# A change to a kernel

A Trainium2 kernel in raw Bass. Each change is traced through the code before it is run; then its result is given, and at the end why.

## The inputs

From the reference program:

~~~python
D_MODEL = 1024
BATCH = 1
SEQ = 256
DEPTH = 2
CHUNK = 64
N_META = 16
SB_HEADS = 8
SB_HEAD_DIM = 64
SB_WIDTH = SB_HEADS * SB_HEAD_DIM
CONV_CH = D_MODEL // 2
CONV_K = 31
D_FF = 2816
Q_BLOCK = 128
NORM_EPS = 1e-6
LN_EPS = 1e-5
IN_SIZES = [SB_WIDTH, SB_WIDTH, SB_WIDTH, CONV_CH, CONV_CH, D_MODEL, D_MODEL]
IN_SPLITS = [int(s) for s in np.cumsum(IN_SIZES)[:-1]]
IN_WIDTH = int(sum(IN_SIZES))
N_MIXERS = 4
RMS_EPS = 1e-6
D_FF_2 = ((8 * D_MODEL // 3 + 255) // 256) * 256
DA_HEAD_DIM = 64
DA_HEADS = D_MODEL // (2 * DA_HEAD_DIM)
DA_QBLOCK = 128
RT_HEADS = 4
RT_KEY_DIM = D_MODEL // RT_HEADS
RT_VAL_DIM = 2 * RT_KEY_DIM
RT_CHUNK = 128
SG_WIDTH = 3 * D_MODEL
SG_GROUPS = 8
SG_CHUNK = 128
LRU_WIDTH = ((4 * D_MODEL // 3 + 255) // 256) * 256
LRU_BLOCK = 128
LRU_BLOCKS = LRU_WIDTH // LRU_BLOCK
CONV_WIDTH = 4
RG_C = 8.0
_drawn_inputs = setup_inputs
def setup_inputs(seed=0):
    out = dict(first_inputs(seed))
    for name, value in second_inputs(seed + 1).items():
        if name != "x":
            out[name + "_2"] = value
    return out
def setup_inputs(seed=0):
    import zlib
    import numpy as np
    out = dict(_drawn_inputs(seed))
    spreads = {}
    factors = {'ffn1_norm_2': 3.791,
     'ffn2_norm_2': 5.923,
     'da_q_gain_2': 4.668,
     'da_k_gain_2': 5.247,
     'da_subln_2': 10.688,
     'rt_subln_2': 58.0}
    for name, (base, spread) in spreads.items():
        noise = np.random.default_rng([zlib.crc32(name.encode()), seed]).standard_normal(out[name].shape)
        drawn = base * np.exp(spread * noise) if base else spread * noise
        out[name] = __import__('jax').numpy.asarray(drawn.astype(out[name].dtype))
    for name, factor in factors.items():
        out[name] = (out[name] * factor).astype(out[name].dtype)
    return out
~~~

## The kernel

This version passes the check below. Parts that the changes do not touch are left out, as marked.

~~~python
import math
from contextlib import ExitStack
import numpy as np
import concourse.bass as bass
from concourse import mybir
D = 1024
KD = D // 128
META = 16
SEQ = 256
T = META + SEQ
FF = 2816
FT = FF // 128
# ... lines 13 to 15 left out
RING = 4
CONV_K = 31
CH = 4
SB_HEADS = 8
DA_HEADS = 8
RT_HEADS = 4
# ... lines 22 to 38 left out
        out.append(dict(P=p, P8=p8, P11=p11, A=a, F=f))
# ... lines 40 to 57 left out
PLACE = list(range(12, 20)) + list(range(4, 12)) + list(range(0, 4)) + list(range(20, 36))
A_SLOT, B_SLOT, V_SLOT, Q_SLOT, K_SLOT, G_SLOT = 12, 16, 0, 4, 8, 20
CPAD = CONV_K - 1
TAPS_AT = 5
def build(nc, w8, w11, xT, small, cst, lam, outT):
# ... lines 63 to 68 left out
    with ctx:
# ... lines 70 to 74 left out
        whi = sb("whi", [128, RING, K11], f32r)
        wlo = sb("wlo", [128, RING, K11], f32r)
# ... lines 77 to 83 left out
        rms_eps, ln_eps, one = (epsilons[:, i:i + 1] for i in range(3))
# ... lines 85 to 124 left out
        with ExitStack() as area:
# ... lines 126 to 146 left out
            dy_hi = sb("dy_hi", [128, DA_HEADS, SEQ], f32r, area)
            dy_lo = sb("dy_lo", [128, DA_HEADS, SEQ], f32r, area)
        with ExitStack() as area:
            rdist = sb("rdist", [128, 384], f32, area)
# ... lines 151 to 156 left out
            rdec = sb("rdec", [128, 384], f32, area)
# ... lines 158 to 160 left out
            ro = sb("ro", [128, 16, SEQ], f32, area)
            rosq = sb("rosq", [128, 4, SEQ], f32, area)
            rro = sb("rro", [128, SEQ], f32, area)
            rg = sb("rg", [128, 2, SEQ], f32, area)
            rsg = sb("rsg", [128, 2, SEQ], f32, area)
            rp = sb("rp", [128, 2, SEQ], f32, area)
            ry_hi = sb("ry_hi", [128, 16, SEQ], f32r, area)
            ry_lo = sb("ry_lo", [128, 16, SEQ], f32r, area)
        bank = [ctx.enter_context(nc.psum_tensor(f"bank{i}", [128, 512], f32)) for i in range(8)]
        NORM = bank[7]
        raw_loaded = [sem(f"raw_loaded{i}") for i in range(RING)]
        hi_ready, lo_ready, panel_used = sem("hi_ready"), sem("lo_ready"), sem("panel_used")
        a_evac = sem("a_evac")
        h_done, u_hi_ready, u_ready = sem("h_done"), sem("u_hi_ready"), sem("u_ready")
# ... lines 175 to 180 left out
        lam_step, lam_exp, table_loaded, stored = (sem(s) for s in ("lam_step", "lam_exp", "table_loaded", "stored"))
# ... lines 182 to 186 left out
        r2_log, d_ro_log, d_rq_log, r_ro_log = (
# ... lines 188 to 205 left out
        d_osum, d_ro_done, d_on_done, d_y_hi, d_y_ready = (
# ... lines 207 to 209 left out
        r_dec, r_at_done, r_at_hi, r_at_ready, r_av_full, r_o_done = (
            sem(s) for s in ("r_dec", "r_at_done", "r_at_hi", "r_at_ready", "r_av_full", "r_o_done"))
        r_osq, r_osum, r_ro_done, r_on_done = (sem(s) for s in ("r_osq", "r_osum", "r_ro_done", "r_on_done"))
        r_silu, r_p_done, r_y_hi, r_y_ready = (sem(s) for s in ("r_silu", "r_p_done", "r_y_hi", "r_y_ready"))
# ... lines 214 to 218 left out
        def products(pe, out, slot, k, x_hi, x_lo, first, last):
            w_h, w_l = whi[:, slot, k * 128:k * 128 + 128], wlo[:, slot, k * 128:k * 128 + 128]
            pe.matmul(out, w_h, x_hi, start=first, stop=False)
            pe.matmul(out, w_h, x_lo, start=False, stop=False)
            return pe.matmul(out, w_l, x_hi, start=False, stop=last)
        def act_split(act, n, it=0):
            if not isinstance(it, int) or n < PANELS:
                act.wait_ge(raw_loaded[n % RING], 16 * (n // RING + 1) + 16 * it)
                if n >= RING:
                    act.wait_ge(panel_used, n - RING + 1 + RING * it)
                act.activation(whi[:, n % RING, 0:COLS[n]], raw[:, n % RING, 0:COLS[n]],
                               ACT.Copy).then_inc(hi_ready, 1)
        def dve_split(dve, n, it=0):
            if not isinstance(it, int) or n < PANELS:
                dve.wait_ge(hi_ready, n + 1 + RING * it)
                dve.tensor_tensor(wlo[:, n % RING, 0:COLS[n]], raw[:, n % RING, 0:COLS[n]],
                                  whi[:, n % RING, 0:COLS[n]], ALU.subtract).then_inc(lo_ready, 1)
        def act_update(act, y, f):
            if y == FINAL or y == len(PHASES):
                return
            act.wait_ge(h_done, KD * y + f + 1)
            act.activation(u_hi[:, f, win(y)], h[:, f, win(y)], ACT.Copy,
                           scale=gain[:, y, f:f + 1]).then_inc(u_hi_ready, 1)
        def dve_update(dve, y, f):
            if y == FINAL or y == len(PHASES):
                return
            dve.wait_ge(u_hi_ready, u_base(y) + f + 1)
            dve.scalar_tensor_tensor(out=u_lo[:, f, win(y)], in0=h[:, f, win(y)],
                                     scalar=gain[:, y, f:f + 1], in1=u_hi[:, f, win(y)],
                                     op0=ALU.mult, op1=ALU.subtract).then_inc(u_ready, 1)
        def pool_update(pool, y):
            for f in range(KD):
                pool.wait_ge(h_done, KD * y + f + 1)
                if f == 0:
                    if y > 0:
                        pool.wait_ge(norm_full, y)
                    pool.tensor_tensor(ssq[:, win(y)], h[:, f, win(y)], h[:, f, win(y)],
                                       ALU.mult).then_inc(ssq_done, 1)
                else:
                    pool.wait_ge(ssq_done, KD * y + f)
                    pool.tensor_tensor(sq[:, win(y)], h[:, f, win(y)], h[:, f, win(y)],
                                       ALU.mult).then_inc(sq_done, 1)
# ... lines 261 to 266 stand in the diff
            pe.wait_ge(ssq_done, KD * (y + 1))
            pe.matmul(NORM[:, 0:width(y)], mean_d, ssq[:, win(y)],
                      start=True, stop=True).then_inc(norm_full, 1)
        def act_norm(act, y):
            act.preload_act_table_set(LN_EXP)
            act.wait_ge(norm_full, y + 1)
            act_rsqrt(act, R[:, win(y)], NORM[:, 0:width(y)], rms_eps, log_done, y + 1, R_ready)
        def act_rsqrt(act, out, src, eps, log_done, count, done):
            act.activation(out, src, ACT.Ln, bias=eps).then_inc(log_done, 1)
            act.wait_ge(log_done, count)
            act.activation(out, out, ACT.Exp, scale=-0.5).then_inc(done, 1)
        @block.sync
        def _(sp):
# ... lines 280 to 285 left out
            def panels(n0, count, src, d0, cols):
                def group(it, empty=False):
                    for j in range(RING):
                        n = n0 + j
                        if not empty:
                            sp.wait_ge(lo_ready, n - RING + 1 + RING * it)
                        sp.dma_start(raw[:, n % RING, 0:cols], src[d0 + j + RING * it, :, :])\
# ... lines 293 to 295 left out
                first = 1 if n0 == 0 else 0
                if first:
                    group(0, empty=True)
                with sp.Fori(first, count // RING) as it:
                    group(it)
            for y, kind in enumerate(PHASES):
# ... lines 302 to 315 left out
        def _(pe):
            def ffn(y):
                b, N, W = BASE[y], width(y), win(y)
                def gate_up(it, norm=False):
                    for j in range(RING):
# ... lines 321 to 324 left out
                        for k in range(KD):
# ... lines 326 to 329 left out
                            mm = products(pe, bank[g % 4][:, 0:N], n % RING, k, u_hi[:, k, W],
# ... lines 331 to 339 left out
            def out_proj(y, n0, per_tile, tiles, x, ready, count, N):
                group = RING // per_tile
                with pe.Fori(0, KD // group) as it:
                    for j in range(group):
                        pe.wait_ge(h_done, KD * (y + 1) + j - 1 + group * it)
                        for q in range(per_tile):
                            n = n0 + per_tile * j + q
                            pe.wait_ge(lo_ready, n + 1 + RING * it)
                            for k in range(tiles):
                                K, last = q * tiles + k, per_tile * tiles - 1
                                if j == 0 and K in (0, last - 1, last):
                                    pe.wait_ge(ready, count - (2 if K == 0 else last - K))
                                mm = products(pe, bank[4 + j % 2][:, 0:N], n % RING, k, *x(K),
                                              K == 0, K == last)
                            mm.then_inc(panel_used, 1)
            def mix(y, l):
                b = BASE[y]
                P, A = b["P"], b["A"]
                W2, N2 = win(y + 1), width(y + 1)
                flat = qk[:, :, :].rearrange("p a t -> p (a t)")
                def in_panel(j, it=0, cols=T):
                    pe.wait_ge(lo_ready, P + j + 1 + RING * it)
                    pe.wait_ge(a_evac, A + j - 3 + RING * it)
                    for k in range(KD):
                        if j == 0 and isinstance(it, int) and k in (0, KD - 2, KD - 1):
                            pe.wait_ge(u_ready, u_base(y) + (KD - 2 if k == 0 else k + 1))
                        mm = products(pe, bank[(A + j) % 4][:, 0:cols], (P + j) % RING, k, u_hi[:, k, T - cols:T],
                                      u_lo[:, k, T - cols:T], k == 0, k == KD - 1)
                    mm.then_inc(panel_used, 1)
                def scores(hd):
# ... lines 370 to 374 left out
                    for i, (s0, c0, w) in enumerate(S_TILES):
                        for n, (kt, qt) in enumerate(((0, 8), (0, 12), (4, 8))):
                            ks, qs = (kt + f) * T + s0, (qt + f) * T + s0
                            mm = pe.matmul(bank[6][:, c0:c0 + w], flat[rows, ks:ks + 128],
# ... lines 379 to 381 left out
                def transpose_v():
                    pe.wait_ge(a_evac, A + 20)
                    vf = proj[:, :, :].rearrange("p a t -> p (a t)")
                    for i, (bk, (s0, _, _)) in enumerate(zip((4, 5, 7), S_TILES)):
                        for f in range(4):
                            at = (V_SLOT + f) * T + s0
                            mm = pe.transpose(bank[bk][:, f * 128:f * 128 + 128], vf[:, at:at + 128], ident)
                        mm.then_inc(vt_full, 1)
                def suffix_sums(hd):
# ... lines 391 to 395 left out
                    for n, lk in enumerate((lk_hi, lk_lo)):
                        for i, (s0, c0, w) in enumerate(S_TILES):
                            for i2, (s2, c2, w2) in enumerate(S_TILES[i:]):
                                at = c0 + s2 - s0
                                mm = pe.matmul(bank[4][:, at:at + w2], (ones_r if i2 else tri_r)[:, :],
# ... lines 401 to 403 left out
                def weighted_values(hd):
# ... lines 405 to 410 left out
                    for i, (s0, c0, w) in enumerate(S_TILES):
                        for n, (vv, at) in enumerate(((v_hi, at_hi), (v_hi, at_lo), (v_lo, at_hi))):
                            mm = pe.matmul(bank[5][:, s0:T], vv[:, i, cols], at[:, hd % 2, c0:c0 + w],
                                           start=(i == 0 and n == 0), stop=(i == 2 and n == 2),
                                           skip_group_check=True)
# ... lines 416 to 438 left out
                for part in range(2):
                    x_hi, x_lo = ((ao_hi, ao_lo), (u_hi, u_lo))[part]
                    for p in range(4):
                        n = P + 36 + 4 * part + p
                        pe.wait_ge(lo_ready, n + 1)
# ... lines 444 to 448 left out
                        for ff in range(2):
                            g = A + 36 + 8 * part + 2 * p + ff
                            pe.wait_ge(a_evac, g - 3)
                            for k in range(4):
                                mm = products(pe, bank[g % 4][:, 0:N2], n % RING, 4 * ff + k, x_hi[:, k, W2],
                                              x_lo[:, k, W2], k == 0, k == 3)
                        mm.then_inc(panel_used, 1)
                        if part == 0 and p == 1:
                            pe.wait_ge(ysq_done, CH * (l + 1))
                            for c in range(CH):
                                mm = pe.matmul(bank[6][:, 0:N2], mean_512, cpad[:, c, CPAD:CPAD + N2],
                                               start=(c == 0), stop=(c == CH - 1))
                            mm.then_inc(var_full, 1)
                out_proj(y, P + 44, 1, KD, lambda k: (qk[:, k, W2], qk[:, KD + k, W2]), m_ready,
                         KD * (l + 1), N2)
            def in_panel2(y, j):
                b = BASE[y]
                pe.wait_ge(lo_ready, b["P"] + j + 1)
                pe.wait_ge(a_evac, b["A"] + j - 1)
                for k in range(KD):
                    if j == 0 and k in (0, KD - 2, KD - 1):
                        pe.wait_ge(u_ready, u_base(y) + (KD - 2 if k == 0 else k + 1))
                    mm = products(pe, bank[j % 2][:, 0:SEQ], (b["P"] + j) % RING, k, u_hi[:, k, META:T],
                                  u_lo[:, k, META:T], k == 0, k == KD - 1)
# ... lines 473 to 478 stand in the diff
                    if t == 0:
                        pe_norm(pe, y)
                    if t >= 3:
                        hd = t - 3
                        pe.wait_ge(d_T_ready, hd + 1)
                        if hd >= 1:
                            pe.wait_ge(d_o_done, hd)
                        for i, (c0, t0) in enumerate(((0, 0), (256, 128))):
                            for n, (vv, aa) in enumerate(((dv_hi, dT_hi), (dv_hi, dT_lo), (dv_lo, dT_hi))):
                                mm = pe.matmul(bank[3][:, t0:SEQ], vv[:, hd % 2, 128 * i:128 * i + 128],
                                               aa[:, c0:c0 + SEQ - t0], start=(i == 0 and n == 0),
                                               stop=(i == 1 and n == 2), skip_group_check=True)
                        mm.then_inc(d_av_full, 1)
                    if 1 <= t <= DA_HEADS:
                        pe.wait_ge(a_evac, b["A"] + 3 * t)
                        for i in range(2):
                            mm = pe.transpose(bank[2][:, 128 * i:128 * i + 128],
                                              dv[:, 128 * i:128 * i + 128], ident)
                        mm.then_inc(d_vt_full, 1)
                        pe.wait_ge(d_sq_done, 2 * t)
                        pe.matmul(bank[4][:, :], mean_64, dsq[:, :, :].rearrange("p a t -> p (a t)"),
# ... lines 500 to 511 stand in the diff
                        for dst, src in ((0, 0), (128, 128), (256, 256)):
                            mm = pe.transpose(bank[2][:, dst:dst + 128], da_[:, src:src + 128], ident)
                        mm.then_inc(d_t_full, 1)
                    if 1 <= t <= DA_HEADS:
                        hd = t - 1
                        pe.wait_ge(d_n_ready, hd + 1)
                        if hd >= 1:
                            pe.wait_ge(d_sc_done, 2 * hd)
                        for m in range(2):
                            rows = slice(64 * m, 64 * m + 64)
                            for i, (c0, w) in enumerate(((0, 128), (128, 256))):
                                for n, (qq, kk) in enumerate(((dn_hi, dn_hi), (dn_hi, dn_lo), (dn_lo, dn_hi))):
                                    mm = pe.matmul(bank[6 + m][:, c0:c0 + w],
                                                   qq[rows, 0, 128 * i:128 * i + 128], kk[rows, 1, 0:w],
# ... lines 526 to 533 stand in the diff
                    for c in range(8):
                        in_panel2(y, 8 * t + c)
                        if t == 0 and c == 0:
                            pe_norm(pe, y)
                        if not 1 <= t <= RT_HEADS:
                            continue
                        hd = t - 1
                        if c == 0:
                            pe.wait_ge(a_evac, b["A"] + 8 * t)
                            if hd >= 1:
                                pe.wait_ge(r_v_ready, 2 * hd)
                            for i in range(2):
                                for f in range(4):
                                    mm = pe.transpose(bank[2 + i][:, f * 128:f * 128 + 128],
                                                      rv[:, f, 128 * i:128 * i + 128], ident)
                                mm.then_inc(r_vt_full, 1)
                            pe.wait_ge(r_qk_ready, hd + 1)
                            if hd >= 1:
                                pe.wait_ge(r_at_done, hd)
                            p = hd % 2
                            for i, (s0, c0, w) in enumerate(((0, 0, 256), (128, 256, 128))):
                                for f in range(2):
                                    for n, (kk, qq) in enumerate(((rqk_hi, rqk_hi), (rqk_hi, rqk_lo), (rqk_lo, rqk_hi))):
                                        mm = pe.matmul(bank[6][:, c0:c0 + w], kk[:, p, 2 + f, s0:s0 + 128],
                                                       qq[:, p, f, s0:SEQ],
# ... lines 559 to 565 stand in the diff
                                pe.wait_ge(r_o_done, 2 * hd)
                            for f in range(4):
                                for i, (c0, t0) in enumerate(((0, 0), (256, 128))):
                                    for n, (vv, aa) in enumerate(((rv_hi, rat_hi), (rv_hi, rat_lo), (rv_lo, rat_hi))):
                                        at = 256 * (f % 2) + t0
                                        mm = pe.matmul(bank[4 + f // 2][:, at:at + SEQ - t0],
                                                       vv[:, i, f * 128:f * 128 + 128], aa[:, c0:c0 + SEQ - t0],
                                                       start=(f % 2 == 0 and i == 0 and n == 0),
                                                       stop=(i == 1 and n == 2), skip_group_check=True)
                            mm.then_inc(r_av_full, 1)
                        if c == 7:
                            pe.wait_ge(r_osq, hd + 1)
                            if hd >= 1:
                                pe.wait_ge(r_ro_done, hd)
                            for f in range(4):
                                mm = pe.matmul(bank[7][:, 0:SEQ], mean_512, rosq[:, f, :], start=(f == 0),
                                               stop=(f == 3))
                            mm.then_inc(r_osum, 1)
                out_proj(y, b["P"] + 48, 2, KD, lambda k: (ry_hi[:, k, :], ry_lo[:, k, :]), r_y_ready,
                         16, SEQ)
            layer = 0
            for y, kind in enumerate(PHASES):
                if kind == "ffn":
                    ffn(y)
                elif kind == "mix":
                    mix(y, layer)
                    layer += 1
                elif kind == "final":
                    pe_norm(pe, y)
                elif kind == "da":
# ... lines 596 to 599 left out
        def _(act):
# ... lines 601 to 604 left out
            for f in range(KD // 2):
                act_update(act, 0, f)
            act_split(act, 0)
            for f in range(KD // 2, KD):
                act_update(act, 0, f)
            for n in range(1, RING):
                act_split(act, n)
# ... lines 612 to 617 stand in the diff
            def ffn(y):
                b, W = BASE[y], win(y)
                act_norm(act, y)
                def pair(it):
                    for p in range(2):
                        f, g, F = 2 * it + p, b["A"] + 2 * p, b["F"] + p
                        act.wait_ge(a_evac, g + 1 + RING * it)
                        act.activation(sl[:, p, W], gt[:, p, W], ACT.Silu).then_inc(silu_done, 1)
                        act_split(act, b["P"] + 2 * p + RING, it)
                        act_split(act, b["P"] + 2 * p + 1 + RING, it)
                        act.wait_ge(prod_done, F + 1 + 2 * it)
                        act.activation(hid_hi[:, f, W], pr[:, p, W], ACT.Copy).then_inc(hid_hi_ready, 1)
# ... lines 630 to 632 left out
                for p in range(2):
                    f = FT - 2 + p
                    n = b["P"] + 2 * f
                    act.wait_ge(a_evac, b["A"] + 2 * f + 1)
                    act.activation(sl[:, p, W], gt[:, p, W], ACT.Silu).then_inc(silu_done, 1)
                    act_split(act, n + RING)
                    act_split(act, n + 1 + RING)
                    act.wait_ge(prod_done, b["F"] + f + 1)
                    act.activation(hid_hi[:, f, W], pr[:, p, W], ACT.Copy).then_inc(hid_hi_ready, 1)
                out_proj(y, b["P"] + 2 * FT, 2)
            def mix(y, l):
                b = BASE[y]
                P, A, H = b["P"], b["A"], SB_HEADS * l
                W2, N2 = win(y + 1), width(y + 1)
                act_norm(act, y)
                for j in range(20):
                    act_split(act, P + j + RING)
                    if 4 <= j < 8:
                        act.wait_ge(a_evac, A + j + 1)
                        act.activation(proj[:, B_SLOT + j - 4, :], proj[:, B_SLOT + j - 4, :],
                                       ACT.Sigmoid).then_inc(b_gate, 1)
                    if 8 <= j < 16:
                        i = j - 8
                        act.wait_ge(a_evac, A + j + 1)
                        act.activation(qk[:, 8 + i if i < 4 else i - 4, :], proj[:, PLACE[j], :],
                                       ACT.Copy).then_inc(qk_hi_ready, 1)
# ... lines 659 to 710 left out
                for c in range(CH):
                    act.wait_ge(yn_done, CH * l + c + 1)
                    act.activation(proj[:, A_SLOT + c, W2], proj[:, A_SLOT + c, W2], ACT.Silu,
                                   scale=conv_w(l, c, CONV_K + 1), bias=conv_w(l, c, CONV_K + 2))\
# ... lines 715 to 727 left out
            def da(y):
                b = BASE[y]
                P, A = b["P"], b["A"]
                act_norm(act, y)
                for t in range(DA_HEADS + 3):
                    if 2 <= t <= DA_HEADS + 1:
                        act.wait_ge(d_nmax, t - 1)
                        for i, (c0, w) in enumerate(((0, 128), (128, 256))):
                            for m in range(2):
                                j = 2 * i + m
                                act.activation(dp[:, m, c0:c0 + w], dsc[:, m, c0:c0 + w], ACT.Exp,
                                               bias=dst[:, 4 + j:5 + j], accum_out=dst[:, 8 + j:9 + j])\
                                   .then_inc(d_exps, 1)
                    if t < DA_HEADS:
                        act_split(act, P + 3 * t + RING)
                    if 1 <= t <= DA_HEADS:
                        act.wait_ge(d_vt_full, t)
                        act.activation(dv_hi[:, (t - 1) % 2, :], bank[2][:, 0:SEQ], ACT.Copy).then_inc(d_v_hi, 1)
                        act.wait_ge(d_qksum, t)
                        act_rsqrt(act, drq[:, :, :].rearrange("p a t -> p (a t)"), bank[4][:, :], rms_eps,
# ... lines 748 to 751 left out
                    if 1 <= t <= DA_HEADS:
                        act.wait_ge(d_n_done, 2 * t)
                        act.activation(dn_hi[:, :, :], dn[:, :, :], ACT.Copy).then_inc(d_n_hi, 1)
                    if t < DA_HEADS:
                        act_split(act, P + 3 * t + 1 + RING)
                    if t >= 3:
                        act.wait_ge(d_osum, t - 2)
                        act_rsqrt(act, dro[:, :], bank[5][:, 0:SEQ], rms_eps, d_ro_log, t - 2, d_ro_done)
                    if t < DA_HEADS:
                        act_split(act, P + 3 * t + 2 + RING)
                        act.wait_ge(a_evac, A + 3 * t + 2)
                        for i in range(2):
                            act.activation(dsq[:, i, :], dqk[:, t % 2, i, :], ACT.Square).then_inc(d_sq_done, 1)
                    if t >= 3:
                        act.wait_ge(d_on_done, t - 2)
                        act.activation(dy_hi[:, t - 3, :], don[:, :], ACT.Copy).then_inc(d_y_hi, 1)
                    if 2 <= t <= DA_HEADS + 1:
                        act.wait_ge(d_t_full, t - 1)
                        act.activation(dT_hi[:, :], bank[2][:, 0:384], ACT.Copy).then_inc(d_T_hi, 1)
                out_proj(y, P + 24, 1)
            def rt(y):
# ... lines 773 to 791 stand in the diff
                        if not 1 <= t <= RT_HEADS:
# ... lines 793 to 813 stand in the diff
                if kind == "ffn":
                    ffn(y)
                elif kind == "mix":
                    mix(y, layer)
                    layer += 1
                elif kind == "final":
                    act_norm(act, y)
                    act.wait_ge(lam_step, 2)
                    act.activation(lam2[:, 0:2], lam2[:, 0:2], ACT.Exp).then_inc(lam_exp, 1)
                    for f in range(KD):
                        act_update(act, y + 1, f)
                elif kind == "da":
# ... lines 826 to 829 left out
        def _(dve):
            for tile, value in ((rms_eps, RMS_EPS), (ln_eps, LN_EPS), (one, 1.0)):
# ... lines 832 to 834 left out
            for i in range(2):
                dve.wait_ge(x_loaded[i], 16)
                for f in range(half * i, half * i + half):
                    dve.tensor_copy(h[:, f, :], proj[:, f, :]).then_inc(h_done, 1)
                for f in range(half * i, half * i + half):
                    dve_update(dve, 0, f)
                if i == 0:
                    dve_split(dve, 0)
            for n in range(1, RING):
                dve_split(dve, n)
# ... lines 845 to 861 stand in the diff
                def tile(n, g, F, f, p, it, last):
                    it4, it2 = (RING * it, 2 * it) if not last else (0, 0)
                    dve.wait_ge(panel_used, n + 1 + it4)
                    dve.tensor_tensor(gt[:, p, W], bank[g % 4][:, 0:N], R[:, W], ALU.mult).then_inc(a_evac, 1)
                    dve.wait_ge(panel_used, n + 2 + it4)
                    dve.tensor_tensor(up[:, p, W], bank[(g + 1) % 4][:, 0:N], R[:, W], ALU.mult).then_inc(a_evac, 1)
                    dve_split(dve, n + RING, it)
                    dve.wait_ge(silu_done, F + 1 + it2)
                    dve.wait_ge(a_evac, g + 2 + it4)
                    dve.tensor_tensor(pr[:, p, W], sl[:, p, W], up[:, p, W], ALU.mult).then_inc(prod_done, 1)
                    dve_split(dve, n + 1 + RING, it)
                    dve.wait_ge(hid_hi_ready, F + 1 + it2)
                    dve.tensor_tensor(hid_lo[:, f, W], pr[:, p, W], hid_hi[:, f, W], ALU.subtract)\
                       .then_inc(hid_ready, 1)
                dve.wait_ge(R_ready, y + 1)
                with dve.Fori(0, FT // 2 - 1) as it:
                    for p in range(2):
                        tile(b["P"] + 2 * p, b["A"] + 2 * p, b["F"] + p, 2 * it + p, p, it, False)
                for p in range(2):
                    f = FT - 2 + p
                    tile(b["P"] + 2 * f, b["A"] + 2 * f, b["F"] + f, f, p, 0, True)
                out_proj(y, b["P"] + 2 * FT, 2, 0.5, N)
            def mix(y, l):
                b = BASE[y]
                P, A, H = b["P"], b["A"], SB_HEADS * l
                W2, N2 = win(y + 1), width(y + 1)
                f0 = T - N2
# ... lines 889 to 891 left out
                def read_out(j):
                    dve.wait_ge(panel_used, P + j + 1)
                    cols = T if j < 20 else N2
                    src, dst = bank[(A + j) % 4][:, 0:cols], proj[:, PLACE[j], T - cols:T]
                    if 8 <= j < 12:
                        dve.scalar_tensor_tensor(out=dst, in0=src, scalar=64 ** -0.5, in1=R[:, :],
                                                 op0=ALU.mult, op1=ALU.mult).then_inc(a_evac, 1)
                    else:
                        dve.tensor_tensor(dst, src, R[:, T - cols:T], ALU.mult).then_inc(a_evac, 1)
# ... lines 901 to 1013 left out
            def da(y):
                b = BASE[y]
                P, A, W = b["P"], b["A"], win(y)
# ... lines 1017 to 1023 left out
                for t in range(DA_HEADS + 3):
# ... lines 1025 to 1041 left out
                    if 1 <= t <= DA_HEADS:
                        dve.wait_ge(d_n_hi, hd + 1)
                        dve.tensor_tensor(dn_lo[:, :, :], dn[:, :, :], dn_hi[:, :, :], ALU.subtract).then_inc(d_n_ready, 1)
                    if 2 <= t <= DA_HEADS + 1:
# ... lines 1046 to 1049 left out
                        dve.tensor_scalar(dst[:, 13:16:2], dst[:, 13:16:2], lam2[:, 2:3], None,
                                          ALU.mult).then_inc(d_c1, 1)
                        dve.wait_ge(d_c1, hd + 1)
                        for i, (c0, w) in enumerate(((0, 128), (128, 256))):
                            dve.tensor_scalar(dt1[:, c0:c0 + w], dp[:, 1, c0:c0 + w], dst[:, 13 + 2 * i:14 + 2 * i],
                                              None, ALU.mult).then_inc(d_t1, 1)
                        for i, (c0, w) in enumerate(((0, 128), (128, 256))):
                            dve.wait_ge(d_t1, 2 * hd + i + 1)
                            dve.scalar_tensor_tensor(out=da_[:, c0:c0 + w], in0=dp[:, 0, c0:c0 + w],
                                                     scalar=dst[:, 12 + 2 * i:13 + 2 * i], in1=dt1[:, c0:c0 + w],
                                                     op0=ALU.mult, op1=ALU.add).then_inc(d_a_done, 1)
                    if t < DA_HEADS:
                        read_out(3 * t + 2, dv[:, :])
                    if t >= 3:
                        dve.wait_ge(d_ro_done, t - 2)
                        dve.scalar_tensor_tensor(out=don[:, :], in0=do_[:, :], scalar=sub_gain, in1=dro[:, :],
                                                 op0=ALU.mult, op1=ALU.mult).then_inc(d_on_done, 1)
                    if 2 <= t <= DA_HEADS + 1:
                        dve.wait_ge(d_T_hi, t - 1)
                        dve.tensor_tensor(dT_lo[:, :], bank[2][:, 0:384], dT_hi[:, :], ALU.subtract)\
                           .then_inc(d_T_ready, 1)
                    if 1 <= t <= DA_HEADS:
                        hd = t - 1
                        if hd == 0:
                            dve.wait_ge(table_loaded, 16 * 3)
                        dve.wait_ge(d_s_full, hd + 1)
                        for m in range(2):
                            dve.scalar_tensor_tensor(out=dsc[:, m, :], in0=dist[:, :], scalar=-slopes[hd],
                                                     in1=bank[6 + m][:, 0:384], op0=ALU.mult,
                                                     op1=ALU.add).then_inc(d_sc_done, 1)
                        dve.wait_ge(d_sc_done, 2 * (hd + 1))
                        dve.tensor_reduce(dst[:, 0:2], dsc[:, :, 0:128], AX.X, ALU.max).then_inc(d_max_done, 1)
                        dve.tensor_reduce(dst[:, 2:4], dsc[:, :, 128:384], AX.X, ALU.max).then_inc(d_max_done, 1)
                        dve.wait_ge(d_max_done, 2 * (hd + 1))
                        dve.tensor_scalar(dst[:, 4:8], dst[:, 0:4], -1.0, None, ALU.mult).then_inc(d_nmax, 1)
                    if t >= 3:
# ... lines 1086 to 1096 stand in the diff
                        src = bank[c % 2][:, 0:SEQ]
                        dve.wait_ge(panel_used, P + 8 * t + c + 1)
                        if t >= RT_HEADS:
                            dve.tensor_tensor(rg[:, c % 2, :], src, R[:, W], ALU.mult).then_inc(a_evac, 1)
                        elif c >= 4:
                            dve.tensor_tensor(rv[:, c - 4, :], src, R[:, W], ALU.mult).then_inc(a_evac, 1)
                        else:
# ... lines 1104 to 1122 stand in the diff
                                dve.scalar_tensor_tensor(out=ro[:, f, :], in0=ro[:, f, :], scalar=rt_gain(f), in1=rro[:, :],
                                                         op0=ALU.mult, op1=ALU.mult).then_inc(r_on_done, 1)
                        if not 1 <= t <= RT_HEADS:
                            continue
                        hd = t - 1
                        if c == 1:
                            for i in range(2):
                                dve.wait_ge(r_v_hi, 2 * hd + i + 1)
                                dve.tensor_tensor(rv_lo[:, i, :], bank[2 + i][:, :], rv_hi[:, i, :],
                                                  ALU.subtract).then_inc(r_v_ready, 1)
                        if c == 2:
                            dve.wait_ge(r_s_full, hd + 1)
                            dve.wait_ge(r_dec, hd + 1)
                            dve.tensor_tensor(rat[:, :], bank[6][:, 0:384], rdec[:, :], ALU.mult).then_inc(r_at_done, 1)
# ... lines 1137 to 1148 stand in the diff
                if kind == "ffn":
                    ffn(y)
                elif kind == "mix":
                    mix(y, layer)
                    layer += 1
                elif kind == "final":
                    dve.tensor_tensor(lam_p[:, :, :], lam_in[:, 0:4:2, :], lam_in[:, 1:4:2, :], ALU.mult)\
# ... lines 1156 to 1158 left out
                    dve.tensor_scalar(sub_gain, sub_raw, 1.0 - LAM_INIT, None, ALU.mult).then_inc(lam_step, 1)
                    dve.tensor_scalar(q_gain, q_raw, 64 ** -0.5, None, ALU.mult).then_inc(lam_step, 1)
                    dve.wait_ge(R_ready, y + 1)
                    for f in range(KD):
                        dve.scalar_tensor_tensor(out=h[:, f, META:T], in0=h[:, f, META:T], scalar=gain[:, y, f:f + 1],
                                                 in1=R[:, META:T], op0=ALU.mult, op1=ALU.mult).then_inc(h_done, 1)
                        if f >= 1:
                            dve_update(dve, y + 1, f - 1)
                    dve_update(dve, y + 1, KD - 1)
                    dve.wait_ge(lam_exp, 1)
                    dve.scalar_tensor_tensor(out=lam2[:, 2:3], in0=lam2[:, 1:2], scalar=LAM_INIT, in1=lam2[:, 0:1],
                                             op0=ALU.subtract, op1=ALU.subtract).then_inc(lam_step, 1)
                elif kind == "da":
# ... lines 1172 to 1175 left out
        def _(pool):
# ... lines 1177 to 1183 left out
            for y, kind in enumerate(PHASES):
                if kind in ("mix", "da", "rt"):
                    pool.wait_ge(panel_used, BASE[y]["P"])
                    at = {"mix": 7 * 128, "da": 7 * 128 + SW, "rt": 7 * 128 + SW + 384}[kind]
                    dst = {"mix": smask, "da": dist, "rt": rdist}[kind]
# ... lines 1189 to 1225 left out
def kernel(**inputs):
# ... lines 1227 to 1231 left out
    def panels(w, tiles):
        K, F = w.shape
# ... lines 1234 to 1287 left out
~~~

## The check

Each version is built for the chip and then run in the instruction-level simulator with its race detector on. The run must end, and the outputs must be finite and agree with the reference within bounds. A version can fail by a data race, a semaphore race, a deadlock, NaN or inf, wrong values, a read of memory that it has not written, or a refusal by the build. The simulator fills memory that was never written with NaN and refuses most reads of bytes that still belong to an earlier tile.

## Change 1, to the kernel above

~~~diff
--- before.py
+++ after.py
@@ -261,6 +261,8 @@
                     pool.wait_ge(sq_done, (KD - 1) * y + f)
                     pool.tensor_tensor(ssq[:, win(y)], ssq[:, win(y)], sq[:, win(y)],
                                        ALU.add).then_inc(ssq_done, 1)
+        def norm_step(t):
+            return 0 if t <= RT_HEADS else 1
         def pe_norm(pe, y):
             if y == 0:
                 pe.wait_ge(gain_loaded, 32)
@@ -473,6 +475,23 @@
                 mm.then_inc(panel_used, 1)
             def da(y):
                 b = BASE[y]
+                def out_tiles(f0, f1, k0, k1):
+                    if k0 == 0:
+                        pe.wait_ge(a_evac, b["A"] + 24)
+                    pe.wait_ge(d_y_ready, k1)
+                    for f in range(f0, f1):
+                        n = b["P"] + 24 + f
+                        if k0 == 0:
+                            pe.wait_ge(lo_ready, n + 1)
+                        for k in range(k0, k1):
+                            first = f % 2 == 0 and k == 0
+                            w_h, w_l = (w[:, n % RING, k * 128:k * 128 + 128] for w in (whi, wlo))
+                            for i, (w, x) in enumerate(((w_h, dy_hi), (w_h, dy_lo), (w_l, dy_hi))):
+                                mm = pe.matmul(bank[f // 2][:, SEQ * (f % 2):SEQ * (f % 2) + SEQ], w, x[:, k, :],
+                                               start=(first and i == 0), stop=(k == KD - 1 and i == 2),
+                                               skip_group_check=True)
+                        if k1 == KD:
+                            mm.then_inc(panel_used, 1)
                 for t in range(DA_HEADS + 3):
                     if t < DA_HEADS:
                         in_panel2(y, 3 * t)
@@ -500,12 +519,18 @@
                                   start=True, stop=True).then_inc(d_qksum, 1)
                     if t < DA_HEADS:
                         in_panel2(y, 3 * t + 1)
+                    elif t == DA_HEADS:
+                        out_tiles(0, 2, 0, 5)
+                    else:
+                        out_tiles(0, RING, t - 4, t - 3)
                     if t >= 3:
                         pe.wait_ge(d_osq, t - 2)
                         pe.matmul(bank[5][:, 0:SEQ], mean_128, dosq[:, :], start=True,
                                   stop=True).then_inc(d_osum, 1)
                     if t < DA_HEADS:
                         in_panel2(y, 3 * t + 2)
+                    elif t == DA_HEADS:
+                        out_tiles(2, RING, 0, 5)
                     if 2 <= t <= DA_HEADS + 1:
                         pe.wait_ge(d_a_done, 2 * (t - 1))
                         pe.wait_ge(d_v_ready, min(t, DA_HEADS))
@@ -526,8 +551,16 @@
                                                    start=(i == 0 and n == 0), stop=(n == 2),
                                                    skip_group_check=True)
                         mm.then_inc(d_s_full, 1)
-                out_proj(y, b["P"] + 24, 1, KD, lambda k: (dy_hi[:, k, :], dy_lo[:, k, :]), d_y_ready,
-                         DA_HEADS, SEQ)
+                out_tiles(0, RING, DA_HEADS - 1, DA_HEADS)
+                for f in range(RING, KD):
+                    n = b["P"] + 24 + f
+                    pe.wait_ge(lo_ready, n + 1)
+                    if f >= RING + 2:
+                        pe.wait_ge(h_done, KD * (y + 1) + f - 1)
+                    for k in range(KD):
+                        mm = products(pe, bank[4 + f % 2][:, 0:SEQ], n % RING, k, dy_hi[:, k, :], dy_lo[:, k, :],
+                                      k == 0, k == KD - 1)
+                    mm.then_inc(panel_used, 1)
             def rt(y):
                 b = BASE[y]
                 for t in range(RT_HEADS + 2):
@@ -559,7 +592,7 @@
                                                        start=(i == 0 and f == 0 and n == 0),
                                                        stop=(f == 1 and n == 2), skip_group_check=True)
                             mm.then_inc(r_s_full, 1)
-                        if c == 3:
+                        if c == 4:
                             pe.wait_ge(r_at_ready, hd + 1)
                             pe.wait_ge(r_v_ready, 2 * (hd + 1))
                             if hd >= 1:
@@ -612,6 +645,10 @@
             act.wait_ge(eps_set, 3)
             def out_proj(y, n0, per_tile):
                 for f in range(KD):
+                    if per_tile == 1 and f < KD - 1:
+                        act_split(act, n0 + f + RING)
+                        act_update(act, y + 1, f)
+                        continue
                     act_update(act, y + 1, f)
                     for q in range(per_tile):
                         act_split(act, n0 + per_tile * f + q + RING)
@@ -773,19 +810,29 @@
                 b = BASE[y]
                 P, A = b["P"], b["A"]
                 act_norm(act, y)
+                def gated_hi(j):
+                    act.wait_ge(r_p_done, j + 1)
+                    act.activation(ry_hi[:, j, :], rp[:, j % 2, :], ACT.Copy).then_inc(r_y_hi, 1)
                 for t in range(RT_HEADS + 2):
                     for c in range(8):
                         j = 8 * (t - RT_HEADS) + c
+                        if 2 <= t and c == norm_step(t):
+                            act.wait_ge(r_osum, t - 1)
+                            act_rsqrt(act, rro[:, :], bank[7][:, 0:SEQ], rms_eps, r_ro_log, t - 1, r_ro_done)
+                        if 1 <= t <= RT_HEADS and c == 0:
+                            hd = t - 1
+                            if hd == 0:
+                                act.wait_ge(table_loaded, 16 * 4)
+                            else:
+                                act.wait_ge(r_at_done, hd)
+                            act.activation(rdec[:, :], rdist[:, :], ACT.Exp,
+                                           scale=math.log(1.0 - 2.0 ** (-5 - hd))).then_inc(r_dec, 1)
                         if t >= RT_HEADS:
                             act.wait_ge(a_evac, A + 8 * t + c + 1)
                             act.activation(rsg[:, c % 2, :], rg[:, c % 2, :], ACT.Silu).then_inc(r_silu, 1)
-                        if 2 <= t and c == 0:
-                            act.wait_ge(r_osum, t - 1)
-                            act_rsqrt(act, rro[:, :], bank[7][:, 0:SEQ], rms_eps, r_ro_log, t - 1, r_ro_done)
                         act_split(act, P + 8 * t + c + RING)
-                        if t >= RT_HEADS:
-                            act.wait_ge(r_p_done, j + 1)
-                            act.activation(ry_hi[:, j, :], rp[:, c % 2, :], ACT.Copy).then_inc(r_y_hi, 1)
+                        if j >= 1:
+                            gated_hi(j - 1)
                         if t < RT_HEADS and c == 3:
                             act.wait_ge(a_evac, A + 8 * t + 4)
                             act.activation(rqk_hi[:, t % 2, :, :], rqk[:, t % 2, :, :], ACT.Copy).then_inc(r_qk_hi, 1)
@@ -793,21 +840,16 @@
                             continue
                         hd = t - 1
                         if c == 0:
-                            if hd == 0:
-                                act.wait_ge(table_loaded, 16 * 4)
-                            else:
-                                act.wait_ge(r_at_done, hd)
-                            act.activation(rdec[:, :], rdist[:, :], ACT.Exp,
-                                           scale=math.log(1.0 - 2.0 ** (-5 - hd))).then_inc(r_dec, 1)
                             for i in range(2):
                                 act.wait_ge(r_vt_full, 2 * hd + i + 1)
                                 act.activation(rv_hi[:, i, :], bank[2 + i][:, :], ACT.Copy).then_inc(r_v_hi, 1)
                         if c == 2:
                             act.wait_ge(r_at_done, hd + 1)
                             act.activation(rat_hi[:, :], rat[:, :], ACT.Copy).then_inc(r_at_hi, 1)
-                        if c == 4:
+                        if c == 5:
                             act.wait_ge(r_o_done, 2 * (hd + 1))
                             act.activation(rosq[:, :, :], ro[:, 4 * hd:4 * hd + 4, :], ACT.Square).then_inc(r_osq, 1)
+                gated_hi(15)
                 out_proj(y, P + 48, 2)
             layer = 0
             for y, kind in enumerate(PHASES):
@@ -845,17 +887,20 @@
             dve.wait_ge(const_loaded, CONST_LOADS * 16)
             dve.tensor_copy(ones_r[:, :], ones_f).then_inc(const_r, 1)
             dve.tensor_copy(tri_r[:, :], tri_f).then_inc(const_r, 1)
-            def out_proj(y, n0, per_tile, factor, N):
+            def out_proj(y, n0, per_tile, factor, N, sources=None):
                 W = win(y if N == width(y) else y + 1)
                 for f in range(KD):
+                    src = sources[f] if sources else bank[4 + f % 2][:, 0:N]
                     dve.wait_ge(panel_used, n0 + per_tile * (f + 1))
-                    dve.scalar_tensor_tensor(out=h[:, f, W], in0=bank[4 + f % 2][:, 0:N], scalar=factor,
+                    dve.scalar_tensor_tensor(out=h[:, f, W], in0=src, scalar=factor,
                                              in1=h[:, f, W], op0=ALU.mult, op1=ALU.add).then_inc(h_done, 1)
+                    if per_tile == 1 and f > 0:
+                        dve_update(dve, y + 1, f - 1)
                     if f == KD - 1:
                         dve_update(dve, y + 1, f)
                     for q in range(per_tile):
                         dve_split(dve, n0 + per_tile * f + q + RING)
-                        if q == 0 and f < KD - 1:
+                        if per_tile == 2 and q == 0 and f < KD - 1:
                             dve_update(dve, y + 1, f)
             def ffn(y):
                 b, N, W = BASE[y], width(y), win(y)
@@ -1086,11 +1131,20 @@
                         dve.wait_ge(d_y_hi, t - 2)
                         dve.tensor_tensor(dy_lo[:, t - 3, :], don[:, :], dy_hi[:, t - 3, :],
                                           ALU.subtract).then_inc(d_y_ready, 1)
-                out_proj(y, P + 24, 1, 1.0, SEQ)
+                out_proj(y, P + 24, 1, 1.0, SEQ,
+                         [bank[f // 2][:, SEQ * (f % 2):SEQ * (f % 2) + SEQ] if f < RING
+                          else bank[4 + f % 2][:, 0:SEQ] for f in range(KD)])
             def rt(y):
                 b = BASE[y]
                 P, A, W = b["P"], b["A"], win(y)
                 dve.wait_ge(R_ready, y + 1)
+                def gated(j):
+                    dve.wait_ge(r_silu, j + 1)
+                    dve.wait_ge(r_on_done, 4 * (j // 4 + 1))
+                    dve.tensor_tensor(rp[:, j % 2, :], ro[:, j, :], rsg[:, j % 2, :], ALU.mult).then_inc(r_p_done, 1)
+                def gated_lo(j):
+                    dve.wait_ge(r_y_hi, j + 1)
+                    dve.tensor_tensor(ry_lo[:, j, :], rp[:, j % 2, :], ry_hi[:, j, :], ALU.subtract).then_inc(r_y_ready, 1)
                 for t in range(RT_HEADS + 2):
                     for c in range(8):
                         j = 8 * (t - RT_HEADS) + c
@@ -1104,19 +1158,16 @@
                             dve.scalar_tensor_tensor(out=rqk[:, t % 2, c, :], in0=src,
                                                      scalar=1.0 if c < 2 else 256 ** -0.5, in1=R[:, W],
                                                      op0=ALU.mult, op1=ALU.mult).then_inc(a_evac, 1)
-                        if t >= RT_HEADS:
-                            dve.wait_ge(r_silu, j + 1)
-                            dve.wait_ge(r_on_done, 4 * (j // 4 + 1))
-                            dve.tensor_tensor(rp[:, c % 2, :], ro[:, j, :], rsg[:, c % 2, :], ALU.mult).then_inc(r_p_done, 1)
+                        if j >= 1:
+                            gated(j - 1)
                         dve_split(dve, P + 8 * t + c + RING)
-                        if t >= RT_HEADS:
-                            dve.wait_ge(r_y_hi, j + 1)
-                            dve.tensor_tensor(ry_lo[:, j, :], rp[:, c % 2, :], ry_hi[:, j, :], ALU.subtract).then_inc(r_y_ready, 1)
+                        if j >= 1:
+                            gated_lo(j - 1)
                         if t < RT_HEADS and c == 4:
                             dve.wait_ge(r_qk_hi, t + 1)
                             dve.tensor_tensor(rqk_lo[:, t % 2, :, :], rqk[:, t % 2, :, :], rqk_hi[:, t % 2, :, :],
                                               ALU.subtract).then_inc(r_qk_ready, 1)
-                        if 2 <= t and c == 0:
+                        if 2 <= t and c == norm_step(t):
                             hd = t - 2
                             dve.wait_ge(r_ro_done, hd + 1)
                             for f in range(4 * hd, 4 * hd + 4):
@@ -1137,12 +1188,14 @@
                         if c == 3:
                             dve.wait_ge(r_at_hi, hd + 1)
                             dve.tensor_tensor(rat_lo[:, :], rat[:, :], rat_hi[:, :], ALU.subtract).then_inc(r_at_ready, 1)
-                        if c == 4:
+                        if c == 5:
                             dve.wait_ge(r_av_full, hd + 1)
                             for i in range(2):
                                 at = 4 * hd + 2 * i
                                 dve.tensor_copy(ro[:, at:at + 2, :].rearrange("p a t -> p (a t)"),
                                                 bank[4 + i][:, :]).then_inc(r_o_done, 1)
+                gated(15)
+                gated_lo(15)
                 out_proj(y, P + 48, 2, 1.0, SEQ)
             layer = 0
             for y, kind in enumerate(PHASES):
~~~

### Trace

1. Hunks in diff order.
- `norm_step(t)`: 0 for t ≤ 4, 1 for t = 5.
- PE `da`: `out_tiles` accumulates output tiles 0..3 in halves of banks 0 and 1, reading whi/wlo and dy_hi/dy_lo, with `a_evac`, `d_y_ready`, `lo_ready` and `panel_used`.
- PE `da` loop: calls at t = 8 (two), 9 and 10.
- PE `da` tail: k = 7 of tiles 0..3, then tiles 4..7 in banks 4 and 5.
- PE `rt`: attention-value product moves from c == 3 to c == 4.
- ACT `out_proj`: with per_tile 1, the split precedes the update.
- ACT `rt`: `gated_hi` runs one step late; rsqrt and rdec move; Square moves to c == 5.
- DVE `out_proj`: `sources`, and the update delayed by one tile for per_tile 1.
- DVE `da`: `sources` names bank halves for f < 4.
- DVE `rt`: `gated`/`gated_lo` one step late; norm at `norm_step`; ro copy at c == 5.

2. First accumulation in `out_tiles`. `in_panel2` writes `bank[j % 2]`, so j = 23 uses bank 1. `if k0 == 0: pe.wait_ge(a_evac, b["A"] + 24)` requires all 24 read-outs, freeing banks 0 and 1. The other printed da users sit in banks 2 to 7. For f = 0, k = 0, i = 0, start is True and clears bank 0's bits, data untouched. For f = 1, start is False on columns 256:512; the bits there are clear, so it overwrites. The Trainium skill's PSUM page gives this idiom (start only on the first matmul, disjoint columns). Tiles 2 and 3 do the same in bank 1. No later start touches either bank before the sums end, so the values hold.

3. Do the slices cover k = 0..7 once? Tiles 0, 1 take 0..4 at t = 8 and tiles 2, 3 take 0..4 later at t = 8. Then t = 9 gives k = 5, t = 10 gives k = 6, the tail k = 7. Complete. Waits on `d_y_ready` are 5, 6, 7, 8, and DVE step t raises it to t - 2: 5 at t = 7, 6 at t = 8, 7 at t = 9, 8 at t = 10.

4. Can those waits hang? PE t = 9 wants 6, from the end of DVE t = 8. That chain needs `d_osum` 6, which PE issues at t = 8 after `out_tiles(0, 2, 0, 5)`; that call wants only 5. DVE t = 8 also needs `d_s_full` 8 and `d_t_full` 7, both PE t = 8. The same shape gives 7 and 8. No cycle. ACT has split up to P + 3*7 + 2 + 4 = P + 27 by t = 7, matching the four tiles. The DVE splits inside `read_out` are not printed for da, but the old tail began at P + 28 as the new one does.

5. Slots: panels P+24..P+27 fill the four slots, and `panel_used` for them comes only with `k1 == KD`. Split P+28 waits for P+25, so no slot is overwritten early.

6. Now the handoff in the tail. `out_tiles(0, RING, 7, 8)` runs f = 0: three matmuls into bank 0 columns 0:256, then `if k1 == KD: mm.then_inc(panel_used, 1)`, giving P + 25. Next PE runs f = 1: three matmuls into `bank[f // 2]` = bank 0, columns 256:512. The waits inside this call are `pe.wait_ge(d_y_ready, k1)` before the loop, and nothing per tile since k0 = 7.

7. What does DVE do at P + 25? `dve.wait_ge(panel_used, n0 + per_tile * (f + 1))` with n0 = P + 24, f = 0 is met, and `scalar_tensor_tensor(... in0=src ...)` reads `bank[0][:, 0:256]` on all 128 partitions. Is it ordered with tile 1's matmuls? DVE would need P + 26, which it awaits only for f = 1. PE would need an `h_done` wait before f = 1; the only such wait, `if f >= RING + 2`, is reached in the later loop. So the read of bank 0 and the write of bank 0 are unordered. The columns are disjoint, but the PSUM page says a TensorE write and a VectorE access to one bank × quadrant collide even at disjoint columns, and that the guard must be by bank. Tile 2's read against tile 3's writes in bank 1 has the same gap.

8. Does timing hide it? Tile 1's three 256-column matmuls follow the increment at once, while DVE may be waiting at that point: its last step before `out_proj` is the `d_y_ready` 8 subtraction that released PE. The overlap is real on an ordinary schedule, and no semaphore edge excludes it.

9. Tiles 4..7: bank 4's last reader is ACT's Ln for head 7, bank 5's is the Ln behind `d_ro_done`; both lie behind `d_y_ready` 8. Tile 6 waits `h_done` 8(y+1)+5, which is tile 4's evacuation; tile 7 waits +6. These are ordered.

10. `out_proj` on ACT and DVE, also used by mix. ACT f: split n0+f+4 after `panel_used` n0+f+1, then update f. DVE f: h, update f-1, split. DVE's update f-1 needs ACT's update f-1, which needs h f-1, already done. At f = 7 both run update 7 before the split. No cycle, and all eight updates occur.

11. rt pipeline. Step j: DVE evacuates, `gated(j-1)` needs `r_silu` j from ACT step j-1; ACT `gated_hi(j-1)` needs `r_p_done` j; DVE `gated_lo(j-1)` follows. rsg slot reuse at j is covered since ACT already waited `r_p_done` j-1 at step j-1; rg reuse by DVE's `r_silu` j-1 wait; rp by `r_y_hi`. For j = 8, t = 5, c = 1: the rsqrt wants `r_osum` 4 from PE t = 4, c = 7. `gated(8)` wants `r_on_done` 12, reached at t = 4; `gated(12)` wants 16, reached at t = 5, c = 1. `gated(15)`, `gated_hi(15)`, `gated_lo(15)` finish `r_y_ready` at 16.

12. rt moves: PE c = 4 waits `r_at_ready` (DVE c = 3); DVE c = 5 waits `r_av_full`; ACT c = 5 waits `r_o_done`; PE c = 7 waits `r_osq`. Forward order throughout. rdec still follows `table_loaded` or `r_at_done`.

13. Weighing: sums, counts and rt order all close. What remains open is the bank handoff of steps 6 to 8, present in each of banks 0 and 1. The forecast is a PSUM bank conflict between PE's tile 1 writes and DVE's read of tile 0; the residual chance of passing rests on a detector that compares bytes only.

Verdict before the run: it fails with a data race (chance of passing: 17 in 100).

### Result

The version failed with a data race.

~~~text
PsumBankConflict: PSUM bank conflict (core 0): DVE READ(bank0) and the earlier PE WRITE(bank0) both use PSUM bank 0, partitions 0-31, and nothing orders them: the earlier instruction is PE instruction #11805 and engine DVE is only synchronized with PE instructions through #11802.
Prior Instruction I-6967 :  PE Matmult out=[dt.float32@bank0_set+256:[[512, 128], [1, 256]]] in=[dt.float32r@dy_hi_set+1792:[[2048, 128], [1, 256]], dt.float32r@wlo_set+2304:[[5632, 128], [1, 128]]] start_tensor_calc=False stop_tensor_calc=True tile_size=(128, 128) tile_position=(0, 0)  update:S[panel_used]++1
Current Instruction I-15291 : DVE TensorScalarPtr wait:S[panel_used]>=429 out=[dt.float32@h_set+16:[[2176, 128], [1, 256]]] in=[dt.float32@bank0_set:[[512, 128], [1, 256]], 1, dt.float32@h_set+16:[[2176, 128], [1, 256]]] op0=AluOpType.mult reverse0=False op1=AluOpType.add reverse1=False apply_transpose=False is_tensor_scalar_addr=False is_scalar_tensor_tensor=True is_tensor_tensor_scan=False negate_second_output=False  update:S[h_done]++1
~~~

## Trying a fix

Steps 6 and 7 found this fault. The wait `panel_used>=429` is P + 25, tile 0's count, and covers PE through #11802. #11805 is tile 1's third matmul of k = 7: `bank0_set+256`, `dy_hi_set+1792`. The even tile's read must await its bank partner's count; tiles 2 and 3 likewise.

~~~diff
--- before.py
+++ after.py
@@ -892,5 +892,6 @@
                 for f in range(KD):
                     src = sources[f] if sources else bank[4 + f % 2][:, 0:N]
-                    dve.wait_ge(panel_used, n0 + per_tile * (f + 1))
+                    tail = f | 1 if sources and f < RING else f
+                    dve.wait_ge(panel_used, n0 + per_tile * (tail + 1))
                     dve.scalar_tensor_tensor(out=h[:, f, W], in0=src, scalar=factor,
                                              in1=h[:, f, W], op0=ALU.mult, op1=ALU.add).then_inc(h_done, 1)
~~~

Tiles 0 and 1 are now read from P + 26 on, tiles 2 and 3 from P + 28 on, after the last write to their bank. PE reaches both counts with no wait on DVE's tail, since all four panels are already split, so no cycle arises. Tiles 4 to 7 and the other phases keep their counts. The remaining risk is a second fault that this one hid, in the delayed rt steps or at the next phase's first use of banks 0 and 1. Chance of passing: 88 in 100.

The patched version passed the check.

The pass confirms that the even tile's read was the unordered access and that the later counts close no cycle; the patched version was not run on a chip. The patch cures the fault in both banks without undoing the packing. It gives up the overlap of tile 0's read with tile 1's last matmuls, and of tile 2's with tile 3's. The delayed rt steps passed only together with the rest.

## Why change 1 failed

The deciding rule is ordering by bank and 32-partition quadrant, not by byte, as the PSUM page says; here both accesses cover all 128 partitions. In the earlier kernel the same DVE wait was safe: each tile in flight had its own bank, `bank[4 + j % 2]`, and PE's `h_done` wait kept it off a bank until its evacuation. That page measures such an overlap as an error with wrong data, so a chip would be exposed whenever the two overlap (not run).

The trace in hindsight. Steps 6 and 7 decided it. The message also ends the doubt in step 13 about a detector that "compares bytes only": it names a conflict between disjoint columns of one bank.

Step 11 is false in "For j = 8, t = 5, c = 1": j = 8 × (5 − 4) + 1 = 9. Its counts for `gated(8)` (12) and `gated(12)` (16) recount correctly.

Step 4 said that DVE's split order in da was not printed; the pass agrees with its conclusion, as it does with the rt checks of steps 11 and 12.

To carry over. When a change packs two accumulated tiles into one PSUM bank, check that each evacuation is ordered against every matmul into the same bank and quadrants, not merely after the matmul that finished its own columns. The read may wait for the last matmul into the bank, as in the patch, or the partner's next matmul may wait for the read.
